# A change to a kernel

A Trainium2 kernel in Tile. Each change is traced through the code before it is run; then its result is given, and at the end why.

## The inputs

From the reference program:

~~~python
D_MODEL = 1024
BATCH = 1
SEQ = 256
DEPTH = 2
HEAD_DIM = 64
N_HEADS = D_MODEL // HEAD_DIM
MOBA_HEADS = N_HEADS // 2
DIL_HEADS = N_HEADS - MOBA_HEADS
MOBA_BLOCK = 256
MOBA_TOPK = 3
MOBA_QCHUNK = 16
DIL_PAIRS = ((128, 1), (512, 4), (2048, 16))
DIL_BLOCK = 128
NSA_HEADS = N_HEADS
NSA_GROUPS = 4
NSA_HPG = NSA_HEADS // NSA_GROUPS
NSA_CMP_LEN = 32
NSA_CMP_STRIDE = 16
NSA_CMP_HIDDEN = 2 * HEAD_DIM
NSA_SEL_BLOCK = 64
NSA_SEL_TOPN = 16
NSA_WINDOW = 512
NSA_WIN_BLOCK = 128
NSA_QCHUNK = 32
NSA_FORCE = 1.0e6
REL_BUCKETS = 32
REL_MAX_DIST = 2048
FFN_HIDDEN = -((-8 * D_MODEL) // (3 * 256)) * 256
PLE_DIM = 256
N_EVEN = (DEPTH + 1) // 2
N_ODD = DEPTH // 2
RMS_EPS = 1e-6
ATTN_SCALE = HEAD_DIM ** -0.5
F32 = jnp.float32
N_HEADS_2 = 8
N_KV_HEADS = 2
ATTN_WIDTH = N_HEADS_2 * HEAD_DIM
KV_WIDTH = N_KV_HEADS * HEAD_DIM
WINDOW = 128
BLOCK = 128
ROPE_DIM = HEAD_DIM // 4
ROPE_THETA = 500000.0
CONV_WIDTH = D_MODEL - ATTN_WIDTH
CONV_K = 3
N_EXPERT_GROUPS = 4
def setup_inputs(seed=0):
    out = dict(first_inputs(seed))
    for name, value in second_inputs(seed + 1).items():
        if name != "x":
            out[name + "_2"] = value
    return out
def setup_inputs(seed=0):
    import zlib
    import numpy as np
    out = dict(_drawn_inputs(seed))
    spreads = {}
    factors = {'norm_mix': 5.418,
     'norm_ffn': 2.821,
     'norm_ple': 8.0,
     'qn_moba': 8.0,
     'kn_moba': 8.0,
     'qn_dil': 8.0,
     'kn_dil': 8.0,
     'qn_nsa': 8.0,
     'kn_cmp': 8.0,
     'kn_slc': 8.0,
     'kn_win': 8.0,
     'cmp_k_pos': 7.999,
     'cmp_k_b1': 8.0,
     'cmp_k_b2': 8.0,
     'cmp_v_b1': 8.0,
     'cmp_v_b2': 5.48,
     'attn_sink_2': 8.0,
     'norm_attn_out_2': 4.325,
     'norm_conv_out_2': 4.967,
     'norm_ffn_2': 3.546,
     'b_router_group_2': 5.258,
     'b_router_expert_2': 4.737,
     'norm_final_2': 2.731}
    for name, (base, spread) in spreads.items():
        noise = np.random.default_rng([zlib.crc32(name.encode()), seed]).standard_normal(out[name].shape)
        drawn = base * np.exp(spread * noise) if base else spread * noise
        out[name] = jnp.asarray(drawn.astype(out[name].dtype))
    for name, factor in factors.items():
        out[name] = (out[name] * factor).astype(out[name].dtype)
    return out
~~~

## The kernel

This version passes the check below. Parts that the changes do not touch are left out, as marked.

~~~python
import math
from contextlib import ExitStack
import numpy as np
import concourse.bass as bass
import concourse.tile as tile
from concourse import mybir
from concourse._compat import with_exitstack
F32 = mybir.dt.float32
F32R = mybir.dt.float32r
BF16 = mybir.dt.bfloat16
I32 = mybir.dt.int32
AF = mybir.ActivationFunctionType
# ... lines 13 to 26 left out
def _constants():
    p = np.arange(128)
    t = np.arange(S).reshape(2, 128).T
# ... lines 30 to 60 left out
def _cols(a):
    return a.reshape(-1, 128).T
# ... lines 63 to 128 left out
class Split:
    def __init__(self, nc, ring, size):
        self.nc, self.ring, self.size = nc, ring, size
        self.jobs, self.at, self.made, self.free, self.low, self.pools = [], {}, {}, [], [], []
        self.second = nc.vector
# ... lines 134 to 140 left out
    def make(self, spare=0):
# ... lines 142 to 161 left out
        self.low.append((self.second, vl, src, vh, key if last else None))
# ... lines 163 to 181 left out
class Side:
    def __init__(self):
        self.jobs = []
    def later(self, n, fn):
        self.jobs.append([n, None, fn])
    def spawn(self, gen):
        self.step([0, gen, None])
    def step(self, job):
# ... lines 190 to 193 left out
        try:
            job[0] = next(gen)
# ... lines 196 to 198 left out
    def tick(self):
        now, self.jobs = self.jobs, []
        for job in now:
            job[0] -= 1
            if job[0] <= 0:
                self.step(job)
            else:
                self.jobs.append(job)
    def drain(self):
        while self.jobs:
            self.tick()
@with_exitstack
def tile_kernel(ctx: ExitStack, tc: tile.TileContext, x, out, cat, sat, stop=None):
# ... lines 212 to 229 left out
    side = Side()
# ... lines 231 to 266 left out
        def __init__(self, gain, to=None, low=None):
# ... lines 268 to 381 left out
    with ExitStack() as c1:
# ... lines 383 to 393 left out
        def plan_rows(name, w, nk, blocks=None):
            n1 = int(w.shape[1])
            for b in blocks or range((n1 + 511) // 512):
# ... lines 397 to 408 left out
                                  2 * q + 2 == kk)
        def plan_chunks(name, w, c2):
            ring.add((name, "t", c2), [(0, (2, 1024), w[256 * c2:256 * c2 + 256, :].rearrange("(k p) n -> p k n", p=128))])
            for s2 in range(2):
                split.add((name, 2 * c2 + s2), (name, "t", c2), lambda t, s2=s2: t[:, 1024 * s2:1024 * s2 + 1024], s2 == 1)
        def plan_rest(i):
            plan_rows(f"pp{i}", x["w_ple_proj"][i], 2)
            n = F // 128
            for j2 in range(n // 2):
                for nm in ("gate", "up"):
                    w = x["w_ffn_" + nm][i]
                    ring.add((nm, i, j2), [(0, (8, 256), w[:, 256 * j2:256 * j2 + 256].rearrange("(k p) n -> p k n", p=128))])
                ring.add(("d", i, j2), [(0, (2, 1024), x["w_ffn_down"][i][256 * j2:256 * j2 + 256, :].rearrange("(k p) n -> p k n", p=128))])
            def down(j):
                split.add(("d", i, j), ("d", i, j // 2), lambda t, s2=j % 2: t[:, 1024 * s2:1024 * s2 + 1024], j % 2 == 1)
            for j in range(n):
                for nm in ("gate", "up"):
                    split.add((nm, i, j), (nm, i, j // 2),
                              lambda t, s2=j % 2: t.rearrange("p (k n) -> p k n", k=8)[:, :, 128 * s2:128 * s2 + 128], j % 2 == 1)
                if 0 < j <= n - LATE:
                    down(j - 1)
            for j in range(n - LATE, n):
                down(j)
            plan_rows(f"pg{i}", x["w_ple_gate"][i], 8)
        plan_rows("ab", x["w_in_ab"][0], 8, [0, 1, 3, 4, 2, 5])
        for c2 in range(4):
            plan_chunks("oab", x["w_out_ab"][0], c2)
        plan_rest(0)
        plan_rows("nsa", x["w_in_nsa"][0], 8, [2])
        plan_rows("nsa", x["w_in_nsa"][0], 8, [3])
        for n in "kv":
            ring.add("w1" + n, [(0, (16, 128), x[f"cmp_{n}_w1"][0].rearrange("(j p) n -> p j n", p=128))])
        plan_rows("nsa", x["w_in_nsa"][0], 8, [0, 4])
        ring.add("gates", [(0, (8, 48), x["w_in_nsa"][0][:, 2560:2608].rearrange("(k p) n -> p k n", p=128))])
        split.add("gates", "gates", lambda t: t[:, :384].rearrange("p (k n) -> p k n", k=8), True)
        plan_rows("nsa", x["w_in_nsa"][0], 8, [1])
        for c2 in range(4):
            plan_chunks("onsa", x["w_out_nsa"][0], c2)
        plan_rest(1)
        for l in range(2):
            plan_hybrid(l)
            plan_moe(l)
        def proj(name, b, nq, pair=None, skew=None, mid=None, bank=acc, ahead=True):
            o = [bank(), bank()]
            xh, xl = pair or (XH, XL)
            def piece(q, t):
                vh, vl = split.get((name, b, q), ahead)
                for c in range(2):
                    k = 2 * q + c
                    mm3(o[t], xh[:, t, k], xl[:, t, k], vh[:, c, :], vl[:, c, :], k == 0, k == 2 * nq - 1)
            if skew:
                for t in range(2):
                    for q in range(nq):
                        if q == nq - 1 and t == 0:
                            skew()
                        if q == nq - 1 and t and mid:
                            mid()
                        piece(q, t)
                        if t:
                            split.done((name, b, q))
                        if q % 2:
                            side.tick()
                    yield t, o[t]
                return
            for q in range(nq):
                for t in range(2):
                    piece(q, t)
                split.done((name, b, q))
                side.tick()
            yield 0, o[0]
            yield 1, o[1]
        def proj2(*a, **k):
            return [o for _, o in proj(*a, **k)]
        def head_norm(o, nh, double=False, slow=False):
            ss = small.tile([128, 2, nh], F32, name="hss", tag=f"hss{nh}", bufs=2)
            for t in range(2):
                sq = ptile([128, 512], F32, "sq")
                nc.scalar.activation(sq[:, :64 * nh], o[t][:, :64 * nh], AF.Square)
                nc.vector.tensor_reduce(out=ss[:, t], in_=sq[:, :64 * nh].rearrange("p (h d) -> p h d", h=nh), axis=AX.X, op=ALU.add)
            if slow:
# ... lines 489 to 496 stand in the diff
                w = r[:, t * nh:t * nh + nh].unsqueeze(2).to_broadcast([128, nh, 64])
                if double:
                    for j in range(2):
                        nc.vector.tensor_mul(qn.rearrange("p (h j d) -> p h j d", h=nh, j=2)[:, :, j], v, w)
                else:
                    nc.vector.tensor_mul(qn[:, :64 * nh].rearrange("p (h d) -> p h d", h=nh), v, w)
                res.append(qn)
            return res
        def heads(o, nh, double, dst, scale, slow=False):
            qn = yield from head_norm(o, nh, double, slow)
            yield 0 if slow else 2
            n = int(dst.shape[1])
            for t in range(2):
                pt = wps()
                for c in range(n):
                    nc.tensor.transpose(pt[:, 128 * c:128 * c + 128], qn[t][:, 128 * c:128 * c + 128], ident)
                nc.scalar.activation(dst[:, :, 128 * t:128 * t + 128], pt[:, :128 * n].rearrange("p (c n) -> p c n", c=n), AF.Copy, scale=scale)
                if not (slow and t == 0):
                    yield 0
        def att_scores(sc, qT, kT, hp, kp):
            for lo, qs, n in ((0, slice(128, 256), 256), (256, slice(0, 128), 128)):
                for j in range(2):
                    r = slice(64 * j, 64 * j + 64)
                    nc.tensor.matmul(sc[j][:, lo:lo + n], qT[r, hp, qs], kT[r, kp, 0:n], start=True, stop=True)
        def att_bias(sc, T, hp):
            p = ptile([128, 2, 384], F32, "p", bufs=3)
            m = small.tile([128, 4], F32, name="m", tag="m")
            for j in range(2):
                nc.vector.tensor_tensor_reduce(out=p[:, j, 0:256], in0=sc[j][:, 0:256], in1=T[:, 2 * hp + j, :], scale=1.0,
                                               scalar=-3.0e38, op0=ALU.add, op1=ALU.max, accum_out=m[:, j:j + 1])
                nc.vector.tensor_tensor_reduce(out=p[:, j, 256:384], in0=sc[j][:, 256:384], in1=T[:, 2 * hp + j, 128:256], scale=1.0,
                                               scalar=-3.0e38, op0=ALU.add, op1=ALU.max, accum_out=m[:, 2 + j:3 + j])
            nm = small.tile([128, 4], F32, name="nm", tag="nm")
            nc.vector.tensor_scalar(nm, m, -1.0, None, ALU.mult)
            return p, nm
        def att_exp(p, nm):
            l = small.tile([128, 4], F32, name="l", tag="l")
            for j in range(2):
                nc.scalar.activation(p[:, j, 0:256], p[:, j, 0:256], AF.Exp, bias=nm[:, j:j + 1], accum_out=l[:, j:j + 1])
                nc.scalar.activation(p[:, j, 256:384], p[:, j, 256:384], AF.Exp, bias=nm[:, 2 + j:3 + j], accum_out=l[:, 2 + j:3 + j])
            return l
        def att_scale(p, l, gate):
            r = small.tile([128, 4], F32, name="r", tag="r")
            nc.vector.reciprocal(r, l)
            if gate is not None:
                nc.vector.tensor_mul(r, r, gate)
            for j in range(2):
                nc.vector.tensor_scalar(p[:, j, 0:256], p[:, j, 0:256], r[:, j:j + 1], None, ALU.mult)
                nc.vector.tensor_scalar(p[:, j, 256:384], p[:, j, 256:384], r[:, 2 + j:3 + j], None, ALU.mult)
        def att_transpose(pa, pb, p):
            for j in range(2):
                nc.tensor.transpose(pa[:, 256 * j:256 * j + 128], p[:, j, 256:384], ident)
                nc.tensor.transpose(pa[:, 256 * j + 128:256 * j + 256], p[:, j, 0:128], ident)
            for j in range(2):
                nc.tensor.transpose(pb[:, 128 * j:128 * j + 128], p[:, j, 128:256], ident)
        def att_take(pa, pb):
            ta = ptile([128, 2, 256], F32, "ta", tag="qn", bufs=4)
            tb = ptile([128, 2, 128], F32, "tb", bufs=3)
            nc.scalar.copy(ta, pa.rearrange("p (j n) -> p j n", j=2))
            nc.vector.tensor_copy(tb, pb[:, 0:256].rearrange("p (j n) -> p j n", j=2))
            return ta, tb
        def att_values(o, ta, tb, v, first, last):
            for j in range(2):
                nc.tensor.matmul(o[64 * j:64 * j + 64, :], v[0][j], ta[:, j, :], start=first, stop=False, skip_group_check=True)
            for j in range(2):
                nc.tensor.matmul(o[64 * j:64 * j + 64, 128:256], v[1][j], tb[:, j, :], start=False, stop=last, skip_group_check=True)
        def bias_tiles(rows):
            tiles = {}
            def get(q):
                for i in range(q, min(q + 2, len(rows))):
                    if i not in tiles:
                        tiles[i] = ptile([128, 4, 256], F32, "T")
                        src = bass.AP(tensor=rows_d.tensor, offset=rows_d.offset + rows[i] * 128 * 384 + 127, ap=[[383, 128], [128 * 384, 4], [1, 256]])
                        nc.gpsimd.dma_start(tiles[i], src)
                return tiles[q]
            return get
        class Attention:
            def __init__(self, units, T, end, mid, extra=None):
                self.units, self.T, self.end, self.mid, self.extra = units, T, end, mid, extra
                self.p, self.m, self.l, self.taken = {}, {}, {}, []
# ... lines 577 to 580 left out
            def scores(self, u):
                if u < len(self.units):
                    att_scores(self.sc, *self.units[u][:4])
            def bias(self, u):
                if u < len(self.units):
                    hp = self.units[u][2]
                    self.p[u], self.m[u] = att_bias(self.sc, self.T(hp // 2), hp % 2)
            def expo(self, u):
                if u < len(self.units):
                    self.l[u] = att_exp(self.p[u], self.m[u])
            def scale(self, u):
                if u < len(self.units):
                    att_scale(self.p[u], self.l[u], self.units[u][4])
            def values(self, u):
                if u < 0 or not self.units[u][7]:
                    return
                hp, o = self.units[u][2], self.pbo[:, 256:512]
                for i, (v, ta, tb) in enumerate(self.taken):
                    att_values(o, ta, tb, v, i == 0, i == len(self.taken) - 1 and not self.extra)
                self.taken = []
                if self.extra:
                    self.extra(hp, o)
                self.end(hp, o)
            def start(self):
                for u in range(2):
# ... lines 606 to 610 left out
                    yield 2
                self.scores(2)
            def run(self):
                n = len(self.units)
                for u in range(n):
# ... lines 616 to 623 left out
                    self.taken.append((self.units[u][5],) + att_take(self.pa, self.pbo))
                    side.tick()
                self.values(n - 1)
                held.clear()
        def att_out(c, o):
# ... lines 629 to 631 left out
        class OutProj:
            def __init__(self, name):
                self.name, self.o = name, None
            def chunk(self, c, ts=(0, 1), ahead=True):
                if self.o is None:
                    self.o = [[acc(), acc()] for _ in range(2)]
                vh, vl = split.get((self.name, c), ahead)
                for t in ts:
                    for b in range(2):
                        bs = slice(512 * b, 512 * b + 512)
                        mm3(self.o[t][b], XH[:, t, c], XL[:, t, c], vh[:, bs], vl[:, bs], c == 0, c == 7)
                if ts[-1] == 1:
                    split.done((self.name, c))
            def finish(self, nxt):
                for t in range(2):
                    self.chunk(7, (t,), False)
                add_tiles((0, 1), self.o, nxt)
        def ple_inputs(i, pp):
            pin = ptile([128, 2, 256], F32, "pin", bufs=1)
            nc.gpsimd.dma_start(pin, x["p"][i, 0].rearrange("(t p) d -> p t d", p=128))
            yield 2
            pp.extend(ptile([128, 2, 2, 128], F32R, "p" + n, bufs=1) for n in "hl")
            for t in range(2):
# ... lines 655 to 660 left out
                yield 0
# ... lines 662 to 665 left out
        def ffn(i, nm, nxt):
# ... lines 667 to 679 left out
            for j in range(n):
# ... lines 681 to 697 left out
                side.tick()
# ... lines 699 to 707 left out
        def ple(i, nm, pv, nxt):
            for b in range(2):
                split.second = nc.gpsimd if b else nc.vector
# ... lines 711 to 719 left out
            split.second = nc.vector
        rows_d = dram.tile([24, 128, 384], F32, name="rows_d")
        cbias = keep.tile([128, 2, 16, 16], F32, name="cbias")
        def bias_rows():
# ... lines 724 to 731 left out
            yield 3
# ... lines 733 to 739 left out
        def block_bias():
# ... lines 741 to 743 left out
            yield 0
# ... lines 745 to 750 left out
            yield 0
# ... lines 752 to 754 left out
        with Phase("mixer0"):
            ring.pump(2)
            side.spawn(bias_rows())
# ... lines 758 to 774 left out
            T = bias_tiles([0, 4, 16, 20])
            pp, pv = [], {}
            for n, (b, dst, mx, scale) in enumerate(((0, qT, 0, gq[:, 0:1]), (1, kT, 0, 1.0), (3, qT, 1, gq[:, 1:2]), (4, kT, 1, 1.0))):
                o = proj2("ab", b, 4, skew=None if n else lambda: nm.turn(1))
                side.spawn(heads(o, 8, False, dst[:, 4 * mx:4 * mx + 4], scale))
            T(0)
            outp = OutProj("oab")
            units = []
            for hp in range(8):
                vv = [[V[:, t, 128 * hp + 64 * j:128 * hp + 64 * j + 64] for j in range(2)] for t in range(2)]
                units.append((qT, kT, hp, hp, None, vv, True, True))
            att = Attention(units, T, att_out, lambda u: u > 1 and outp.chunk(u - 2, ahead=False))
            for mx in range(2):
                if mx:
                    side.drain()
                    att.hold()
                    side.spawn(att.start())
                    side.spawn(ple_inputs(0, pp))
# ... lines 793 to 795 left out
            side.drain()
            att.run()
            bb = block_bias()
            next(bb)
            nm = Norm(M["nf0"], XH, XL)
            outp.chunk(6)
            ple_product(0, 0, pp, pv)
            outp.finish(nm)
            ple_product(0, 1, pp, pv)
            nm.turn(0)
            next(bb)
# ... lines 807 to 823 left out
        def compress(n, src, at, use):
# ... lines 825 to 838 left out
            yield 1
# ... lines 840 to 857 left out
            yield 2
            po = wps()
            nc.tensor.matmul(po[:64, :64], w, M["w2" + n], start=True, stop=True)
            r = ptile([64, 64], F32, "cr", bufs=1)
            nc.vector.tensor_add(r, po[:64, :64], M["b2" + n][:64, :])
            yield from use(r)
        def nsa(nm, nxt):
            T = bias_tiles([0, 4, 8, 12])
            kc2 = ptile([128, 4, 32], F32, "kc2", bufs=1)
            vcz = ptile([128, 2, 8, 64], F32, "vcz", bufs=1)
            nc.gpsimd.memset(kc2, 0.0)
            def use_k(kc):
                junk = ptile([64, 64], F32, "cj", bufs=1)
                ss = small.tile([64, 1], F32, name="css", tag="css")
                nc.scalar.activation(junk, kc, AF.Square, accum_out=ss)
                r = rs(ss, 1.0 / 64, 1, 64)
                kd = ptile([64, 128], F32, "kd", bufs=1)
                for j in range(2):
                    nc.vector.tensor_scalar(kd[:, 64 * j:64 * j + 64], kc, r, None, ALU.mult)
                yield 1
                pt = wps()
                nc.tensor.transpose(pt[:, :64], kd, ident[:64, :64])
                for j in range(2):
                    r_ = slice(64 * j, 64 * j + 64)
                    nc.vector.tensor_scalar(kc2[r_, :, 16 * j:16 * j + 16], pt[r_, :64].rearrange("p (g c) -> p g c", g=4), M["kn_cmp"][r_], None, ALU.mult)
            def use_v(vc):
                yield 1
                pt = wps()
                for hh in range(2):
                    nc.tensor.matmul(pt[:, 64 * hh:64 * hh + 64], C["sel"][:64, 128 * hh:128 * hh + 128], vc, start=True, stop=True)
                for hh in range(2):
                    nc.vector.tensor_mul(vcz[:, hh], pt[:, 64 * hh:64 * hh + 64].unsqueeze(1).to_broadcast([128, 8, 64]),
                                         C["vmask"].unsqueeze(2).to_broadcast([128, 8, 64]))
            kvt = ptile([128, 2, 8, 128], F32, "kvt", tag="qT", bufs=1)
            o = proj2("nsa", 2, 4, skew=lambda: nm.turn(1))
            for t in range(2):
                ev = kvt[:, t].rearrange("p g (j d) -> p g j d", j=2)
                nc.scalar.copy(ev[:, :, 0], o[t].rearrange("p (g d) -> p g d", g=8))
                nc.vector.tensor_copy(ev[:, :, 1], ev[:, :, 0])
            kv = [kvt[:, t] for t in range(2)]
            side.later(1, lambda: side.spawn(compress("k", kv, 0, use_k)))
            side.later(3, lambda: side.spawn(compress("v", kv, 4, use_v)))
            def keys(o, name, gain):
                kT = ptile([128, 4, S], F32, name, bufs=1)
                return kT, heads(o, 4, True, kT, gain)
            def values(o, name):
                v = ptile([128, 2, 256], F32, name, bufs=1)
                for t in range(2):
                    nc.scalar.copy(v[:, t], o[t][:, 256:512])
                return v
            o3 = proj2("nsa", 3, 4)
            vs = values(o3, "vs")
            ksT, st = keys(o3, "ksT", M["kn_slc"])
            side.spawn(st)
            qT = ptile([128, 8, S], F32, "qT", bufs=1)
            gq = ptile([128, 1], F32, "gq", bufs=1)
            nc.vector.tensor_scalar(gq, M["qn_nsa"], 0.125, None, ALU.mult)
            o = proj2("nsa", 0, 4)
            side.spawn(heads(o, 8, False, qT[:, 0:4], gq))
            split.second = nc.gpsimd
            o = proj2("nsa", 4, 4)
            vw = values(o, "vw")
            kwT, st = keys(o, "kwT", M["kn_win"])
            side.spawn(st)
            ge = ptile([128, 2, 48], F32, "ge", bufs=1)
            gt = ptile([48, S], F32, "gt", tag="sq")
            gates = ptile([128, 3, 8, 4], F32, "gates", bufs=1)
            gc = ptile([128, 2, 16], F32, "gcm", bufs=1)
            def gate_steps(po):
                nc.vector.tensor_scalar(gt, po, -80.0, None, ALU.max)
                nc.scalar.activation(gt, gt, AF.Exp, scale=-1.0)
                nc.vector.tensor_scalar(gt, gt, 1.0, None, ALU.add)
                yield 1
                pt = wps()
                for t in range(2):
                    nc.tensor.transpose(pt[:, 48 * t:48 * t + 48], gt[:, 128 * t:128 * t + 128], ident[:48, :48])
                nc.vector.reciprocal(ge, pt[:, 0:96].rearrange("p (t n) -> p t n", t=2))
                for t in range(2):
                    for j in range(2):
                        nc.vector.tensor_copy(gates[:, :, :, 2 - 2 * t + j], ge[:, t].rearrange("p (hp j b) -> p j b hp", j=2, b=3)[:, j])
                    nc.vector.tensor_scalar(gc[:, t], ge[:, t].rearrange("p (h b) -> p b h", b=3)[:, 0], C["valid"][:, t:t + 1], None, ALU.mult)
            vh, vl = split.get("gates")
# ... lines 940 to 945 stand in the diff
            ptc = ptile([128, 2, S], F32, "ptc", bufs=1)
            def blocks(hh):
                pt = wps()
                for t in range(2):
                    for i in range(4):
                        hp = 4 * hh + i
                        nc.tensor.matmul(pt[:, 128 * t + 32 * i:128 * t + 32 * i + 32], qT[:, hp, 128 * t:128 * t + 128], kc2[:, hp // 2, :], start=True, stop=True)
                pc = ptile([128, 2, 8, 16], F32, "pc", tag="sq")
                mx = small.tile([128, 2, 8], F32, name="cmx", tag="cmx", bufs=2)
                nc.vector.tensor_add(pc, pt[:, 0:256].rearrange("p (t h c) -> p t h c", t=2, c=16), cbias[:, :, 8 * hh:8 * hh + 8])
                nc.vector.tensor_reduce(out=mx, in_=pc, axis=AX.X, op=ALU.max)
                nc.vector.tensor_sub(pc, pc, mx.unsqueeze(3).to_broadcast([128, 2, 8, 16]))
                nc.scalar.activation(pc, pc, AF.Exp)
                yield 0
                nc.vector.tensor_reduce(out=mx, in_=pc, axis=AX.X, op=ALU.add)
                nc.vector.reciprocal(mx, mx)
                nc.vector.tensor_mul(mx, mx, gc[:, :, 8 * hh:8 * hh + 8])
                nc.vector.tensor_mul(pc, pc, mx.unsqueeze(3).to_broadcast([128, 2, 8, 16]))
                yield 0
                pt = wps()
                for t in range(2):
                    nc.tensor.transpose(pt[:, 128 * t:128 * t + 128], pc[:, t].rearrange("p h c -> p (h c)"), ident)
                nc.scalar.copy(ptc[:, hh], pt[:, 0:256])
            def extra(hp, o):
                for j in range(2):
                    nc.tensor.matmul(o[64 * j:64 * j + 64, :], vcz[:, hp // 4, (2 * hp + j) % 8, :], ptc[:, hp // 4, :],
                                     start=False, stop=True, skip_group_check=True)
            pp, pv = [], {}
            outp = OutProj("onsa")
            units = []
            for hp in range(8):
                g = hp // 2
# ... lines 978 to 984 stand in the diff
                yield 1
                yield from ple_inputs(1, pp)
            def late_queries():
                o = [acc(), acc()]
                for q in range(4):
                    vh, vl = split.get(("nsa", 1, q), q < 3)
                    for t in range(2):
                        for c in range(2):
                            k = 2 * q + c
# ... lines 994 to 1011 stand in the diff
            nxt.turn(0)
            nxt.turn(1)
            return pv
        first = ("mix0", "ffn0", "ple0")
        if stop not in first:
            with Phase("mixer1"):
                nxt = Norm(M["nf1"], XH, XL)
                pv = nsa(nm, nxt)
                nm = nxt
        if stop not in first + ("mix1",):
            nxt = Norm(M["m20"], XH, XL)
            qkv = rest(1, nm, nxt)
            nm = nxt
    RING2, RING3, SPLIT2, SPLIT3, MID = 5, 5, 6, 6, 0
    split2.spare = 0
    with ExitStack() as c2:
        const2 = c2.enter_context(tc.tile_pool(name="const2", bufs=1, reuse_waits="tile"))
        cst2 = const2.tile([128, int(x["cst2"].shape[1])], F32, name="cst2")
        sm2 = const2.tile([128, int(x["sm2"].shape[1])], F32, name="sm2")
        C.update((k, cst2[:, a:b]) for k, (a, b) in cat[1].items())
        M.update((k, sm2[:, a:b]) for k, (a, b) in sat[1].items())
        nc.gpsimd.dma_start(cst2, x["cst2"])
        nc.gpsimd.dma_start(sm2, x["sm2"])
        X = const2.tile([128, 2, 8, 128], F32, name="X")
        ring.room(c2.enter_context(tc.tile_pool(name="ring2", bufs=RING2, reuse_waits="tile")), RING2)
        ring.pump()
        def chunks(t, n):
            return t.rearrange("p (k n) -> p k n", k=n)
        def mixer(l, qkv, sq, yh, yl):
            qk = ptile([128, 2, 10, 64], F32, "qk", bufs=1)
            kd = ptile([128, 2, 2, 2, 64], F32, "kd", bufs=1)
            V = ptile([128, 2, 128], F32, "V", bufs=1)
            def take(t):
                q, kv = qkv[t]
                nc.scalar.copy(qk[:, t, 0:8], q.rearrange("p (h d) -> p h d", h=8))
                nc.vector.tensor_copy(qk[:, t, 8:10], kv[:, 0:128].rearrange("p (h d) -> p h d", h=2))
                nc.vector.tensor_copy(V[:, t], kv[:, 128:256])
                rt = ptile([128, 4, 10, 8], F32, "rt")
                cos = C["cos"][:, 8 * t:8 * t + 8].unsqueeze(1).to_broadcast([128, 10, 8])
                sin = C["sin"][:, 8 * t:8 * t + 8].unsqueeze(1).to_broadcast([128, 10, 8])
                x1, x2 = qk[:, t, :, 0:8], qk[:, t, :, 8:16]
                for i, (a, b) in enumerate(((x1, cos), (x2, sin), (x2, cos), (x1, sin))):
                    nc.vector.tensor_mul(rt[:, i], a, b)
                nc.vector.tensor_sub(x1, rt[:, 0], rt[:, 1])
                nc.vector.tensor_add(x2, rt[:, 2], rt[:, 3])
                for j in range(2):
                    nc.vector.tensor_copy(kd[:, t, :, j], qk[:, t, 8:10])
            for t in range(2):
                take(t)
            qT = ptile([128, 4, S], F32, "qT", bufs=1)
            kT = ptile([128, 2, S], F32, "kT", bufs=1)
            sink = M[f"sink{l}"]
            wm = C["wmask"].rearrange("p (t n) -> p t n", t=2)
            def parts(br, c, y, gain):
                if c == 0:
                    nc.scalar.activation(sq[:, br], y, AF.Square)
                else:
                    s_ = ptile([128, S], F32, "sqc")
                    nc.scalar.activation(s_, y, AF.Square)
                    nc.gpsimd.tensor_add(sq[:, br], sq[:, br], s_)
                g = gain[:, c:c + 1]
                nc.scalar.activation(yh[:, br, c], y, AF.Copy, scale=g)
                nc.vector.scalar_tensor_tensor(yl[:, br, c], y, g, yh[:, br, c], ALU.mult, ALU.subtract)
            def scores(hp):
                sc = [acc(), acc()]
                for t in range(2):
                    for j in range(2):
                        r = slice(64 * j, 64 * j + 64)
                        nc.tensor.matmul(sc[j][:, 256 * t:256 * t + 256], qT[r, hp, 128 * t:128 * t + 128], kT[r, hp // 2, :], start=True, stop=True)
                p = X.rearrange("p a k n -> p (a k n)").rearrange("p (u j t n) -> p u j t n", u=2, j=2, t=2)[:, hp % 2]
                m = small.tile([128, 2, 2], F32, name="m2", tag="m2")
                l_ = small.tile([128, 2, 2], F32, name="l2", tag="l2")
                e = small.tile([128, 2, 2], F32, name="e2", tag="e2")
                for j in range(2):
                    for t in range(2):
                        nc.vector.tensor_tensor_reduce(out=p[:, j, t], in0=sc[j][:, 256 * t:256 * t + 256], in1=wm[:, t], scale=1.0,
                                                       scalar=sink[:, 2 * hp + j:2 * hp + j + 1], op0=ALU.add, op1=ALU.max, accum_out=m[:, j, t:t + 1])
                nc.vector.tensor_scalar(m, m, -1.0, None, ALU.mult)
                nc.vector.tensor_add(e, m, sink[:, 2 * hp:2 * hp + 2].unsqueeze(2).to_broadcast([128, 2, 2]))
                for j in range(2):
# ... lines 1092 to 1117 left out
            def attention():
# ... lines 1119 to 1126 left out
                yield 0
                s = [scores(0)]
                yield 0
                s.append(scores(1))
                scale(*s[0])
                yield 0
                for hp in range(4):
# ... lines 1134 to 1136 left out
                    yield 0
                    values(hp, tk)
                    if hp < 2:
                        s.append(scores(hp + 2))
                        yield 0
            side.later(1, lambda: side.spawn(attention()))
            for c in range(4):
                pu, pb = wps(), wps()
                for nm, o in (("u", pu[:, 0:256]), ("c", pu[:, 256:512]), ("b", pb[:, 0:256])):
# ... lines 1146 to 1150 left out
                    side.tick()
# ... lines 1152 to 1161 left out
            side.drain()
# ... lines 1163 to 1514 left out
~~~

## The check

Each version is built for the chip and then run in the instruction-level simulator with its race detector on. The run must end, and the outputs must be finite and agree with the reference within bounds. A version can fail by a data race, a semaphore race, a deadlock, NaN or inf, wrong values, a read of memory that it has not written, or a refusal by the build. The simulator fills memory that was never written with NaN and refuses most reads of bytes that still belong to an earlier tile. Tile gives a tile its slot at its first write; tiles of one tag take their slots in the order in which the code first writes them, while other ready work may be reordered; a deadlock over slots is found when the kernel is built. The race detector takes semaphore waits and drains, with what follows from them, as order. Queue order serves between TensorE's matmuls and transposes, except in the row-tile case below; on another engine it does not order a compute instruction's write after an earlier compute instruction's read, whatever the distance. It also counts as data races, when nothing orders them, two engines on one PSUM bank and 32-partition quadrant, reads included; two matmuls from different row tiles of one tiling mode into one bank and quadrant; and two Pool instructions in which different Q7 cores both read or both write the same 16 partitions, the cores being counted from each operand's start partition. A wait on an engine's compute instruction covers its earlier compute instructions. Most reads of SBUF or PSUM bytes last written under another tensor's name are refused, padding included.

## Change 1, to the kernel above

~~~diff
--- before.py
+++ after.py
@@ -489,8 +489,6 @@
                 yield 0
             r = rs(ss.rearrange("p t h -> p (t h)"), 1.0 / 64, 2 * nh)
             res = []
-            if slow:
-                yield 0
             for t in range(2):
                 qn = ptile([128, 512], F32, "qn", bufs=4)
                 v = o[t][:, :64 * nh].rearrange("p (h d) -> p h d", h=nh)
@@ -940,6 +938,8 @@
             po = acc()[:48, 0:256]
             for k in range(8):
                 mm3(po, vh[:, k, :], vl[:, k, :], XH[:, :, k], XL[:, :, k], k == 0, k == 7)
+                if k % 4 == 3:
+                    side.tick()
             split.done("gates")
             side.spawn(gate_steps(po))
             T(0)
@@ -978,7 +978,7 @@
                 for b, (kT, v) in enumerate(((ksT, vs), (kwT, vw))):
                     vv = [[v[:, t, 64 * g:64 * g + 64]] * 2 for t in range(2)]
                     units.append((qT, kT, hp, g, gates[:, 1 + b, hp, :], vv, b == 0, b == 1))
-            att = Attention(units, T, att_out, lambda u: outp.chunk(u // 2 - 2, (u % 2,), False) if u > 3 else u < 2 and next(fill), extra)
+            att = Attention(units, T, att_out, lambda u: outp.chunk((u - 3) // 2, ((u - 3) % 2,), False) if u > 2 else u < 2 and next(fill), extra)
             def second(o):
                 yield from heads(o, 8, False, qT[:, 4:8], gq, True)
                 yield from blocks(1)
@@ -994,18 +994,18 @@
                             mm3(o[t], XH[:, t, k], XL[:, t, k], vh[:, c, :], vl[:, c, :], k == 0, k == 7)
                     split.done(("nsa", 1, q))
                     if q == 3:
-                        side.spawn(second(o))
+                        side.later(1, lambda: side.spawn(second(o)))
                     yield
-            side.spawn(blocks(0))
+            side.later(2, lambda: side.spawn(blocks(0)))
             fill = late_queries()
-            side.drain()
             att.hold()
             for _ in att.start():
                 next(fill)
+                side.tick()
             split.second = nc.vector
             att.run()
             side.drain()
-            outp.chunk(6)
+            outp.chunk(6, (1,))
             ple_product(1, 0, pp, pv)
             outp.finish(nxt)
             ple_product(1, 1, pp, pv)
~~~

### Trace

1. Hunks in order.
 - `head_norm`: the second slow `yield 0`, between `rs` and the `qn` products, goes.
 - Gate projection: `side.tick()` after k=3 and k=7, inside the loop that accumulates into `po`.
 - Mid callback: output chunks start at u=3 instead of u=4 (four `acc` banks, `split` keys `onsa`).
 - `late_queries`: `second(o)` starts through `side.later(1, ...)`.
 - `blocks(0)` starts through `later(2, ...)`; the `side.drain()` before `att.hold()` goes; a tick follows each `next(fill)`.
 - After the run, `outp.chunk(6, (1,))` replaces both halves.

2. Output chunk indices. `units` has 16 entries. u=3 gives chunk 0, t=0; u=4 gives chunk 0, t=1; u=9 gives chunk 3, t=0; u=15 gives chunk 6, t=0. `chunk(6, (1,))` adds the missing half and `finish` does chunk 7. `if ts[-1] == 1: split.done` fires once per chunk. Each (c, t) occurs exactly once, with `c == 0` starting and `c == 7` stopping each bank.

3. Is chunk 0 ready at u=3? Head pair hp ends at unit 2hp+1. `self.values(n - 1)` after the loop implies that trip u does `values(u - 1)`; the body is left out. Then `att_out(0)` falls in trip 2 and chunk 0 in trip 3. At the end, unit 13 is closed in trip 14 and chunk 6 is read in trip 15. The passing mixer0 callback reads `u - 2` for one unit per head pair, which is the same distance, so this callback needs no ordering of the hidden body that mixer0 does not already need.

4. Does `att_out` overwrite XH while late queries still need it? `late_queries` yields four times; two calls come from trips 0 and 1, so `start` can yield only twice, once per u. q=3 is at u=1, before `values(1)` at u=2. The XH reads precede the write in the code, and Tile makes the wait.

5. Tick schedule, counting T1 from the first tick of `proj2("nsa", 3, 4)`. Compress k starts at T1, continues at T2 (`yield 1`), and after `yield 2` runs at T4; `use_k` finishes at T5, writing `kc2`. Compress v starts at T3, continues T4, T6, and `use_v` ends at T7, so `vcz` is written. This takes the printed yields as all there are. The `ksT` heads are spawned after T4 and write at T6 and T7. The first `qT` half is spawned after T8 and writes at T10 and T11. The `kwT` heads are spawned after T12: `yield 2` leads to t=0 at T14 and t=1 at T15.

6. The new ticks at k=3 and k=7 are T13 and T14. T14 puts transposes into a `wps` bank while `po` is complete but not yet read. The transpose clears written bits only in its own bank, by the Trainium skill's PSUM page, and `po` is a live `acc` tile of another bank. The sum in `po` survives.

7. `gate_steps(po)` is spawned after T14: its first part reads `po` and writes `gt`; `yield 1` leads to T15, which writes `ge`, `gates` and `gc`. Then `later(2, blocks(0))` is registered. `att.hold()`, the u=0 part of `start`, `next(fill)`, then T15. The u=1 part, `next(fill)`, then T16.

8. Does attention read anything too early now that the drain is gone? Unit 0 scores read `qT[.., 0]` and `ksT`, complete at T11 and T7. Unit 1 reads `kwT`, complete at T15, and `scores(1)` is in the u=1 part, after T15. `scale(0)` reads `gates`, written at T15; whether `start` scales unit 0 already in its u=0 part stands in left-out lines. The single `sc` pair needs scores and bias only there. No printed line places the scale before T15.

9. `blocks(0)` starts at T16, one tick after `gc` and long after `kc2`. It reads `pt` in the same step, yields, normalises at T17 (end of trip 0), and writes `ptc[:, 0]` at T18 (end of trip 1). `extra(0)` reads it in `values(1)`, trip 2. It is just in time with the one printed tick per trip, and more ticks would only make it earlier.

10. `second(o)`: registered in trip 1's callback, it fires at T18; `spawn` runs the squares at once and appends itself to the fresh `self.jobs`. T19 (trip 2) does `rs` and both `qn`, since the yield between them is gone. T20 (trip 3) does both transposes into `qT[:, 4:8]`. Formerly the spawn did the squares, T18 `rs`, T19 `qn`, T20 transposes. The `qT` writes therefore land in the same trip as before, and unit 8's scores see the same order.

11. Are the late query banks free when `OutProj` takes four `acc` banks at u=3? The last readers of `o` are the `qn` products at T19, end of trip 2. The first write to the new banks is in trip 3. No reader of an old bank is traced after the tile that needs its slot, so no cycle arises here.

12. Slots. Tag `sq`: `gt` is last read at T15, `pc` is written at T16 and last read at T18; `blocks(0)` stands ahead of the later job in the list, so its transpose precedes the new squares even with few slots. Tag `qn`, four slots: the `kwT` pair ends at T15; in trip 3 the live ones are ta2, two `qn` and ta3, exactly four, and the `qn` pair is read in T20 before ta4. That is the old pattern too.

13. `wps()` under the hold: `kwT` t=1, the gate transpose and `blocks(0)` now call it while banks are held. The hold lines are left out. `blocks(1)` and the late heads already called it in the run with `outp` banks live. Each new use writes and evacuates within one step, and neither `pa` nor `pbo` holds live data before trip 0. In trips 0 and beyond only T17 and T18 are new: T17 uses no bank, and T18 writes at the same place between trips as the late heads did.

14. `split` order: gates, `nsa` 1, then `onsa` 0 at u=3, after `done(("nsa", 1, 3))` in trip 1. Chunk 6 is taken at u=15 with `ahead` false, after chunk 5 is done. The key order matches the plan. `ple_inputs` is still complete before `ple_product`.

15. Weighing. No added access is an illegal operand, and the counts land consistently. The riskiest new access is the `gates` and `kwT` read during `start`; the added `side.tick()` after `next(fill)`, which is T15, closes it for unit 1, and for `gates` unless the hidden u=0 part scales. Second is `ptc[:, 0]`, closed by T18 at the end of trip 1. The forecast is that it passes.

Verdict before the run: it passes the check (chance of passing: 80 in 100).

### Result

The version passed the check.

## Why change 1 passed

A near version read memory that it had not written, or went out of bounds:

~~~text
RuntimeError: Attempt to read data for sbuf tensor kwT_4122 (id: 633) accessed memory that's potentially conflicting with
  - c2v_3807 (line 327, id: 579)
~~~

From that version to this one:

~~~diff
--- before.py
+++ after.py
@@ -939,4 +939,6 @@
             for k in range(8):
                 mm3(po, vh[:, k, :], vl[:, k, :], XH[:, :, k], XL[:, :, k], k == 0, k == 7)
+                if k % 4 == 3:
+                    side.tick()
             split.done("gates")
             side.spawn(gate_steps(po))
~~~

The riskiest change is the removal of `side.drain()` before `att.hold()`. That drain used to finish `kwT` before any scores. Now only the tick count does it.

Counting from the first tick of `proj2("nsa", 3, 4)`, the `kwT` heads are spawned after T12. After `yield 2` they write t=0 at T14 and t=1 at T15. The two added ticks under `if k % 4 == 3:` are T13 and T14. The `side.tick()` after the first `next(fill)` in the start loop is T15. Both halves are therefore written before the u=1 part of `start`, where unit 1, the first with `kwT`, is likely scored (that body is left out).

The near version lacks the two projection ticks. Its start loop then supplies only T13 after u=0 and T14 after u=1, so unit 1's scores come before even the first half of `kwT` is written. Its message fits: a read of `kwT_4122` met bytes of `c2v_3807`. It does not name the reader, which is likely the score matmul.

The deciding rule: Tile derives order from the accesses as the code writes them, and a read placed before its tile's first write finds memory that was never written or, as here, another tile's bytes.

On a chip. No chip run of this version is shown, and a pass in the simulator leaves that open.

The trace in hindsight. The forecast was right. Steps 5, 6 and 8 decided it: `kwT` at T14 and T15, the projection ticks as T13 and T14, T15 before unit 1. Step 13 is wrong in one detail: before the change the late heads called `wps()` at the end of trip 3, while the `outp` banks were first taken in trip 4, so of the two only `blocks(1)` had already met them live. Step 15 credits only the tick after `next(fill)`; the near version keeps that tick and fails, so the projection ticks are equally needed, as the trace's own numbering implies. Steps 3, 8, 11 and 13 rest partly on left-out bodies of `start`, `run` and the hold. The pass settles, for the checker, the doubts left open about `gates` in the u=0 part and about `wps()` under the hold.

To carry over. When a drain before a consumer is replaced by counted ticks, number every tick from the producer's spawn through its yields, and confirm that its last write falls before the first read in code order.
